# A change to a kernel

A Trainium2 kernel in Tile. Each change is traced through the code before it is run; then its result is given, and at the end why.

## The inputs

From the reference program:

~~~python
D_MODEL = 1024
BATCH = 1
SEQ = 1024
DEPTH = 2
HEAD_DIM = 64
BLOCK = 128
WINDOW = 128
GRID_W = 64
A_HEADS = 6
A_KV_HEADS = 2
B_HEADS = 6
B_KV_HEADS = 2
C_HEADS = 6
C_V_DIM = 2 * HEAD_DIM
X_HEADS = 4
MEM_LEN = 256
REL_HEADS = 6
REL_BUCKETS = 32
REL_MAX_DIST = 128
ROPE_THETA = 10000.0
EPS = 1e-6
NEG_INF = -1e30
N_EVEN = (DEPTH + 1) // 2
N_ODD = DEPTH // 2
EVEN_MIX = (A_HEADS + B_HEADS + X_HEADS) * HEAD_DIM
ODD_MIX = C_HEADS * C_V_DIM + X_HEADS * HEAD_DIM
EVEN_SPLITS = (A_HEADS * HEAD_DIM, A_KV_HEADS * HEAD_DIM, A_KV_HEADS * HEAD_DIM,
               B_HEADS * HEAD_DIM, B_KV_HEADS * HEAD_DIM, B_KV_HEADS * HEAD_DIM,
               X_HEADS * HEAD_DIM, EVEN_MIX)
ODD_SPLITS = (C_HEADS * HEAD_DIM, C_HEADS * HEAD_DIM, C_HEADS * HEAD_DIM, C_HEADS * HEAD_DIM,
              C_HEADS * C_V_DIM, X_HEADS * HEAD_DIM, ODD_MIX)
EVEN_IN = sum(EVEN_SPLITS)
ODD_IN = sum(ODD_SPLITS)
kernel_name = "hybrid_window_axial_diff_encoder"
def setup_inputs(seed: int = 0) -> dict:
    key = jax.random.key(seed)
    ks = jax.random.split(key, 21)
    f32 = jnp.float32
    nrm = lambda k, shape, s: jax.random.normal(k, shape, f32) * s
    gain = lambda k, shape: 1.0 + 0.02 * jax.random.normal(k, shape, f32)
    dinv = D_MODEL ** -0.5
    return {
        "x": nrm(ks[0], (BATCH, SEQ, D_MODEL), 1.0),
        "mem": nrm(ks[1], (BATCH, MEM_LEN, D_MODEL), 1.0),
        "rel_bias": nrm(ks[2], (REL_BUCKETS, REL_HEADS), 0.5),
        "mem_norm": gain(ks[3], (D_MODEL,)),
        "final_norm": gain(ks[4], (D_MODEL,)),
        "even_norm": gain(ks[5], (N_EVEN, D_MODEL)),
        "even_w_in": nrm(ks[6], (N_EVEN, D_MODEL, EVEN_IN), dinv),
        "even_sink": nrm(ks[7], (N_EVEN, A_HEADS), 1.0),
        "even_q_norm": gain(ks[8], (N_EVEN, HEAD_DIM)),
        "even_k_norm": gain(ks[9], (N_EVEN, HEAD_DIM)),
        "even_w_mem_kv": nrm(ks[10], (N_EVEN, D_MODEL, 2 * X_HEADS * HEAD_DIM), dinv),
        "even_w_out": nrm(ks[11], (N_EVEN, EVEN_MIX, D_MODEL), EVEN_MIX ** -0.5),
        "odd_norm": gain(ks[12], (N_ODD, D_MODEL)),
        "odd_w_in": nrm(ks[13], (N_ODD, D_MODEL, ODD_IN), dinv),
        "odd_lambda_q1": nrm(ks[14], (N_ODD, HEAD_DIM), 0.1),
        "odd_lambda_k1": nrm(ks[15], (N_ODD, HEAD_DIM), 0.1),
        "odd_lambda_q2": nrm(ks[16], (N_ODD, HEAD_DIM), 0.1),
        "odd_lambda_k2": nrm(ks[17], (N_ODD, HEAD_DIM), 0.1),
        "odd_subln": gain(ks[18], (N_ODD, C_V_DIM)),
        "odd_w_mem_kv": nrm(ks[19], (N_ODD, D_MODEL, 2 * X_HEADS * HEAD_DIM), dinv),
        "odd_w_out": nrm(ks[20], (N_ODD, ODD_MIX, D_MODEL), ODD_MIX ** -0.5),
    }
def setup_inputs(seed=0):
    import zlib
    import numpy as np
    out = dict(_drawn_inputs(seed))
    spreads = {}
    factors = {'mem_norm': 8.0,
     'final_norm': 23.778,
     'even_norm': 8.0,
     'even_sink': 8.0,
     'even_q_norm': 8.0,
     'even_k_norm': 8.0,
     'odd_norm': 4.071,
     'odd_lambda_q1': 200.0,
     'odd_subln': 200.0}
    for name, (base, spread) in spreads.items():
        noise = np.random.default_rng([zlib.crc32(name.encode()), seed]).standard_normal(out[name].shape)
        drawn = base * np.exp(spread * noise) if base else spread * noise
        out[name] = __import__('jax').numpy.asarray(drawn.astype(out[name].dtype))
    for name, factor in factors.items():
        out[name] = (out[name] * factor).astype(out[name].dtype)
    return out
~~~

## The kernel

This version passes the check below. Parts that the changes do not touch are left out, as marked.

~~~python
import math
from collections import deque
from contextlib import ExitStack, nullcontext
import numpy as np
import concourse.bass as bass
import concourse.tile as tile
from concourse import mybir
from concourse.masks import make_identity
from concourse._compat import with_exitstack
F32 = mybir.dt.float32
F32R = mybir.dt.float32r
AF = mybir.ActivationFunctionType
ALU = mybir.AluOpType
AX = mybir.AxisListType
P = 128
S = 1024
D = 1024
KT = 8
TT = 8
MEM = 256
EPS = 1e-6
BIG = 3.0e38
# ... lines 23 to 28 stand in the diff
    + [("xq%d" % p, [(1280 + p * P, P)]) for p in range(2)] + [("g%d" % m, [(1536 + m * P, P)]) for m in range(8)],
    [("q%d" % h, [(64 * h, 64), (384 + 64 * h, 64)]) for h in range(6)]
    + [("k%d" % h, [(768 + 64 * h, 64), (1152 + 64 * h, 64)]) for h in range(6)]
    + [("v%d" % h, [(1536 + h * P, P)]) for h in range(6)]
# ... lines 33 to 40 stand in the diff
        self.load = load
        self.done = set()
        self.loaded = {}
        self.cur = None
        self.step = -1
    def _load(self, i):
        if i < len(self.jobs) and i not in self.loaded:
            self.loaded[i] = self.load(self.jobs[i])
# ... lines 49 to 73 left out
        for _ in range(n):
            if not self._advance():
                return
    def ensure(self, *tags):
        for t in tags:
            while t not in self.done:
                if not self._advance():
                    if t in self.done:
                        break
                    raise RuntimeError("job %s is held back at step %d" % (t, self.step))
# ... lines 84 to 88 left out
def encoder_kernel(ctx, tc, A):
    nc = tc.nc
    PSUM = bass.MemoryType.PSUM
    DRAM = bass.MemoryType.DRAM
    def pool(stack, name, side="left", space=None):
# ... lines 94 to 96 left out
    const = pool(ctx, "const")
    wp = pool(ctx, "wp")
    sm = pool(ctx, "sm")
    ps = pool(ctx, "ps", space=PSUM)
    dr = pool(ctx, "dr", space=DRAM)
    def dma(out, in_, eng=None):
        if out.dtype == F32R and in_.dtype == F32R:
            out, in_ = out.bitcast(F32), in_.bitcast(F32)
        (eng or nc.sync).dma_start(out=out, in_=in_)
    ident = const.tile([P, P], F32, name="ident")
# ... lines 107 to 116 stand in the diff
    w_in = [A["w_in0"], A["w_in1"]]
    w_mem = [A["w_mem0"], A["w_mem1"]]
# ... lines 119 to 124 stand in the diff
    def ps_s(name):
        return ps.tile([P, 1024], F32, tag="S", name=name, bufs=2)
    def ps_t(name):
# ... lines 128 to 134 stand in the diff
    def load_w(src, fast=False, after=None):
        his, los = [], []
        for kh in range(2):
            raw = wp.tile([P, 4, P], F32, tag="wr", name="wr", bufs=2)
            dma(raw, src[:, 4 * kh:4 * kh + 4, :])
            hi = wp.tile([P, 4, P], F32R, tag="wh", name="wh", bufs=4)
            lo = wp.tile([P, 4, P], F32R, tag="wl", name="wl", bufs=4)
            with (tc.issue_after(after) if after is not None else nullcontext()):
                nc.vector.tensor_copy(hi, raw)
                (nc.vector if fast else nc.gpsimd).tensor_tensor(out=lo, in0=raw, in1=hi, op=ALU.subtract)
            his.append(hi)
            los.append(lo)
# ... lines 147 to 159 stand in the diff
        pend = []
        for c0 in range(0, ntok, 512):
            n = min(512, ntok - c0)
            acc = ps_a("acc")[:, :n]
            i = 0
# ... lines 165 to 171 stand in the diff
                            pend.extend(consume(c0, n, acc))
                        elif pend:
                            pend.pop(0)()
                        yield
        while pend:
            pend.pop(0)()
            yield
    def split_to(hi, lo, src, scale=None):
        if scale is None:
            nc.scalar.copy(hi, src)
            return nc.vector.tensor_tensor(out=lo, in0=src, in1=hi, op=ALU.subtract)
        else:
            nc.scalar.activation(hi, src, AF.Identity, scale=scale)
            return nc.vector.scalar_tensor_tensor(out=lo, in0=src, scalar=scale, in1=hi,
                                           op0=ALU.mult, op1=ALU.subtract)
    def norm_tile(xt, junk):
        ss = stat("ss")
        nc.scalar.activation(junk, xt, AF.Square, accum_out=ss)
        v = stat("v")
        nc.vector.tensor_scalar(out=v, in0=ss, scalar1=1.0 / D, scalar2=EPS, op0=ALU.mult, op1=ALU.add)
        r = stat("r")
        rstd_from(r, v, 1)
        return r
    def scale_tile(xt, r):
        nc.vector.tensor_scalar(out=xt, in0=xt, scalar1=r, scalar2=None, op0=ALU.mult)
    def transpose_tile(xt, hT, t):
        hh, hl = hT
        for j in range(2):
            T = ps_t("tx")
# ... lines 201 to 205 left out
            split_to(hh[:, 4 * j:4 * j + 4, o], hl[:, 4 * j:4 * j + 4, o], Tv)
    def bcast_row(pl, row, tag, bufs=1):
        t = pl.tile([P, D], F32, tag=tag, name=tag, bufs=bufs)
        dma(t, row.partition_broadcast(P))
        return t
    class Main:
        pass
# ... lines 213 to 219 stand in the diff
        return M.pl.tile([P, 512], dt, tag="sg", name=name, bufs=M.cfg["sg"])
    def new_q(M, name):
        n, b = M.cfg["Q"]
        return M.pl.tile([P, n], F32R, tag="Q", name=name, bufs=b)
    def new_k(M, name):
        return M.pl.tile([P, 1024], F32R, tag="K", name=name, bufs=M.cfg["K"])
    def new_kl(M, name):
        return M.pl.tile([P, 1024], F32R, tag="KL", name=name, bufs=M.cfg["KL"])
    def new_v(M, name):
        return M.pl.tile([P, 8, 2, P], F32R, tag="V", name=name, bufs=M.cfg["V"])
    def q_rows(dst, dc, hi, lo, src_half, hi_half, n=512):
        s = slice(src_half * 64, src_half * 64 + 64)
        a = slice(hi_half * 64, hi_half * 64 + 64)
        b = slice(64 - hi_half * 64, 128 - hi_half * 64)
        dma(dst[a, dc:dc + n], hi[s, :n])
        dma(dst[b, dc:dc + n], lo[s, :n])
    def k_rows(dst, dc, hi, src_half, n=512):
        s = slice(src_half * 64, src_half * 64 + 64)
        dma(dst[0:64, dc:dc + n], hi[s, :n])
        dma(dst[64:128, dc:dc + n], hi[s, :n])
    def v_consume(M, c0, n, acc, put):
        raw = sg(M, "vraw", F32)[:, :n]
# ... lines 242 to 260 left out
        def c(c0, n, acc):
            nc.scalar.activation(gt[:, c0:c0 + n], acc, AF.Silu)
            return []
        return c
    def new_gate(M):
        return M.pl.tile([P, S], F32, tag="gy", name="gy", bufs=M.cfg["gy"])
    def y_evac(M, acc, gt, hr, c0, n=256):
# ... lines 268 to 273 left out
    def run_steps(steps, jobs, hooks=None):
# ... lines 275 to 307 left out
    class Step:
# ... lines 309 to 311 left out
        fill = 0
    def qk(ps_ap, qt, qc, kh, kl, kvh, ks, n):
        r = slice(kvh * 64, kvh * 64 + 64)
        nc.tensor.matmul(ps_ap, qt[:, qc:qc + P], kh[:, ks:ks + n], start=True, stop=False)
        nc.tensor.matmul(ps_ap, qt[r, qc:qc + P], kl[r, ks:ks + n], start=False, stop=True)
# ... lines 317 to 324 stand in the diff
            if st.sub == 0:
                st.grp["pt"] = new_pt(M)
            h, lo = st.grp["pt"]
            for j in range(2):
                T = ps_t("te")
# ... lines 330 to 338 left out
            def c(c0, n, acc):
                hi = sg(M)
                nc.scalar.copy(hi[:, :n], acc)
                nc.vector.tensor_tensor(out=X["kl"][:, p, :], in0=acc, in1=hi[:, :n], op=ALU.subtract)
                for h in range(2):
                    k_rows(X["kh"][:, 2 * p + h, :], 0, hi, h, n)
                return []
# ... lines 346 to 356 left out
        steps = []
        for qb in range(8):
# ... lines 359 to 416 left out
    hl = r1.tile([P, KT, S], F32R, name="hl0")
    hT = (hh, hl)
    M = open_main(right, "right", 0)
    att = ExitStack()
    M.at = pool(att, "att0", "right")
    M.ebufs = 3
    top_stack = ExitStack()
    top = pool(top_stack, "top", "right")
    cosT = top.tile([P, S], F32, name="cosT")
    sinT = top.tile([P, S], F32, name="sinT")
    small = const.tile([P, N_SMALL], F32, name="small")
# ... lines 428 to 453 stand in the diff
            last[0] = split_to(hh[:, k, c], hl[:, k, c], T, small[:, C_GE + k:C_GE + k + 1])
    last = [None]
    def job(jobs, tag, src, run, after=-1):
        jobs.append(dict(tag=tag, src=src, run=run, after=after))
    fast = [True, None]
    ld = lambda j: load_w(j["src"], fast[0], fast[1])
# ... lines 460 to 495 stand in the diff
        return consume
    Bq = [None] * 6
    B = {}
    Aq = [None] * 6
    Ak = {}
    Xq = [None] * 4
    gates = {}
    def bk_dst(c0, f):
# ... lines 504 to 524 stand in the diff
            split_to(hi, lo, acc, -0.125)
            for h in range(2):
                g = 2 * p + h
                if Qs[g] is None:
                    Qs[g] = new_q(M, "q")
                q_rows(Qs[g], c0, hi, lo, h, hi_half(g))
            return []
        return c
    def ak_consume(c0, n, acc):
# ... lines 534 to 536 left out
        hi = sg(M)
        nc.scalar.copy(hi, acc)
        nc.vector.tensor_tensor(out=Ak["kl"][:, c0:c0 + 512], in0=acc, in1=hi, op=ALU.subtract)
# ... lines 540 to 542 left out
    def v_job(store, full):
        def run(w):
            store["v"] = new_v(M, "v")
            put = (put_v_full if full else put_v_kv)(store["v"])
            yield from proj_job(w, hT, S, lambda c0, n, acc: v_consume(M, c0, n, acc, put))
        return run
    def gate_job(m):
        def run(w):
            gates[m] = new_gate(M)
            yield from proj_job(w, hT, S, gate_consume(gates[m]))
# ... lines 553 to 572 stand in the diff
    gt(0, 7)
    add(0, jl, "bk", lambda w: proj_job(w, hT, S, rope_job(1, bk_dst)))
# ... lines 575 to 602 stand in the diff
            T = ps_t("tm")
        Tk = T[:, (k % 2) * 256:(k % 2) * 256 + 256]
# ... lines 605 to 625 stand in the diff
    nc.vector.tensor_copy(vs, vp[0:6, :])
    dma(vec_d, vs)
    dma(skew_d, bass.AP(vec_d.tensor, vec_d.offset, [[512, 6], [0, P], [1, 512]]))
# ... lines 629 to 635 stand in the diff
    le = const.tile([P, 2], F32, name="le")
    nc.scalar.activation(le, ls, AF.Exp)
    nlam = const.tile([P, 1], F32, name="nlam")
    nc.vector.tensor_scalar(out=nlam, in0=le[:, 1:2], scalar1=le[:, 0:1], scalar2=-LAM_INIT,
                            op0=ALU.subtract, op1=ALU.add)
    gs = const.tile([P, 1], F32, name="gs")
    nc.vector.tensor_scalar(out=gs, in0=gsub, scalar1=1.0 - LAM_INIT, scalar2=None, op0=ALU.mult)
    jobs.ensure("m3", "g7")
    fast[0] = False
    def skew_src(h):
        return bass.AP(skew_d.tensor, skew_d.offset + h * P * 512 + 127, [[511, P], [1, 384]])
# ... lines 647 to 662 stand in the diff
                       j * 512, 512)
                mn = stat("mn")
                nc.vector.tensor_reduce(out=mn, in_=Sp, op=ALU.min, axis=AX.X)
                et = new_e(M)
                z = stat("z")
# ... lines 668 to 674 stand in the diff
            if st.sub == 1:
                def s3(h=h, qb=qb, grp=grp):
                    ph, pl_ = grp["pt"]
                    acc = ps_a("ob")[:, :256]
                    n = 0
                    for kt in range(8):
                        for pt in (ph, pl_):
                            nc.tensor.matmul(acc, B["v"][:, kt, h // 3, :], pt[:, kt, :],
                                             start=(n == 0), stop=(n == 15))
# ... lines 684 to 717 stand in the diff
                z = stat("z2", 2)
                for j in range(2):
                    qb = 2 * p + j
                    lo, hi = max(0, qb - 1) * P, min(8, qb + 2) * P
                    c = lo - (qb - 1) * P
                    n = hi - lo
                    qk(Sp[:, j, c:c + n], Aq[h], qb * P, Ak["k"][h // 3], Ak["kl"], h // 3, lo, n)
                    nc.vector.tensor_tensor_reduce(out=et[:, j, c:c + n], in0=Sp[:, j, c:c + n],
                                                   in1=abias[h][:, c:c + n], scale=1.0,
                                                   scalar=nsink[:, h:h + 1], op0=ALU.add, op1=ALU.min,
                                                   accum_out=mn[:, j:j + 1])
                    nc.scalar.activation(et[:, j, c:c + n], et[:, j, c:c + n], AF.Exp,
                                         bias=mn[:, j:j + 1], scale=-1.0, accum_out=z[:, j:j + 1])
                es = stat("es", 2)
                nc.scalar.activation(es, mn, AF.Exp, bias=sinkb[:, h:h + 1], scale=1.0)
                nc.vector.tensor_tensor(out=z, in0=z, in1=es, op=ALU.add)
                rz = stat("rz2", 2)
                nc.vector.reciprocal(rz, z)
                for j in range(2):
# ... lines 737 to 748 stand in the diff
                    T = ps_t("ta")
                    for r in range(r0, r1_):
                        nc.tensor.transpose(T[:, r * P:(r + 1) * P], e[0][:, j, r * P:(r + 1) * P], ident)
                    Tv = T.rearrange("p (k c) -> p k c", k=4)[:, r0:r1_, :]
                    o = slice(j * P, j * P + P)
                    split_to(ph[:, j + r0:j + r1_, o], pl_[:, j + r0:j + r1_, o], Tv)
            st.s2 = s2
            def s3(h=h, p=p, grp=grp):
                ph, pl_ = grp["pt"]
                acc = ps_a("oa")[:, :256]
                seq = [(1, 0, 256), (2, 0, 256)]
# ... lines 760 to 764 left out
                for s, c, w in seq:
                    for pt in (ph, pl_):
                        nc.tensor.matmul(acc[:, c:c + w], Ak["v"][:, 2 * p - 1 + s, h // 3, :],
                                         pt[:, s, c:c + w], start=(n == 0), stop=(n == 2 * len(seq) - 1),
                                         skip_group_check=True)
# ... lines 770 to 780 stand in the diff
        if top_stack is not None and "bq2" in jobs.done and "topped" not in abias:
            top_stack.close()
            abias["topped"] = True
        if "g2" in jobs.done:
# ... lines 785 to 791 stand in the diff
    jobs.drain()
    top_stack.close()
    att.close()
    right.close()
    def out_proj(l, hT_next, stack):
        op = pool(stack, "op%d" % l, "right" if l == 0 else "left")
        if wpool[0] is None:
            (left if l == 0 else right).close()
            wpool[0] = pool(left if l == 0 else right, "wo%d" % l, "left" if l == 0 else "right")
        gb = bcast_row(op, A["odd_norm"][0] if l == 0 else A["final_norm"], "gb")
        while len(wout) < 16:
# ... lines 803 to 862 stand in the diff
    hh1 = r2.tile([P, KT, S], F32R, name="hh1")
    hl1 = r2.tile([P, KT, S], F32R, name="hl1")
# ... lines 865 to 870 left out
    hT = (hh1, hl1)
    M = open_main(left, "left", 1)
    M.at = M.pl
    M.ebufs = 4
    jl = []
    C = [dict() for _ in range(6)]
    gates = {}
# ... lines 878 to 882 left out
            def c(c0, n, acc):
                hi = sg(M)
                nc.scalar.copy(hi, acc)
                nc.vector.tensor_tensor(out=C[h]["kl"][:, c0:c0 + 512], in0=acc, in1=hi, op=ALU.subtract)
                for m in range(2):
                    k_rows(C[h]["k"][m], c0, hi, m)
                return []
            yield from proj_job(w, hT, S, c)
        return run
    def half_q(store, p, hi_half):
        def c(c0, n, acc):
            hi, lo = sg(M), sg(M)
            split_to(hi, lo, acc, -0.125)
            for m in range(2):
                q = new_q(M, "cq")
                store[(2 * p + m, c0 // 512)] = q
                q_rows(q, 0, hi, lo, m, hi_half(m))
# ... lines 900 to 910 stand in the diff
    for p in range(2):
        add(1, jl, "xq%d" % p, lambda w, p=p: proj_job(w, hT, S, half_q(Xq1, p, lambda m: m)))
    for tag, src, run in mem_jobs(M, 1, memT, X):
        job(jl, tag, src, run)
    gt(1, 6)
    gt(1, 7)
# ... lines 917 to 923 left out
    jobs = Jobs(jl, ld)
# ... lines 925 to 933 left out
    steps = x_steps(M, X, gates, 3, lambda h, qb: (Xq1[(h, qb // 4)], (qb % 4) * P), (ysc[1][0], ysc[1][1]))
    for st in steps:
        st.need = ("xq0", "xq1", "m3")
    for h in range(6):
        for qb in range(8):
# ... lines 939 to 988 left out
                    sq = M.pl.tile([P, 256], F32, tag="sq", name="sqc", bufs=2)
# ... lines 990 to 1021 left out
            steps.append(st)
    def hooks1(i):
        if "g5" in jobs.done:
# ... lines 1025 to 1031 stand in the diff
    jobs.drain()
    left.close()
    st1 = ExitStack()
# ... lines 1035 to 1037 left out
_INS = ["x", "mem", "rel_bias", "final_norm", "odd_norm"]
def _tiled(w, pieces):
    t = np.concatenate([w[:, c:c + n] for c, n in pieces], axis=1)
    return t.reshape(8, P, P).transpose(1, 0, 2)
def _layout(inputs):
    g = {k: np.asarray(v) for k, v in inputs.items()}
# ... lines 1044 to 1058 stand in the diff
def _constants():
    inv = (1.0 / (np.float32(10000.0) ** (np.arange(0, 32, 2, dtype=np.float32) / np.float32(32)))).astype(np.float32)
    t = np.arange(S)
    row = (t // 64).astype(np.float32)
# ... lines 1063 to 1074 stand in the diff
    large = 8 + (np.log(nf / np.float32(8)) / np.float32(math.log(16.0)) * np.float32(8)).astype(np.int32)
    large = np.minimum(large, 15)
    b = np.where(rel > 0, 16, 0) + np.where(n < 8, n, large)
    onehot = (np.arange(32)[:, None] == b[None, :]).astype(np.float32)
    r = np.arange(384)[None, :] - 128 - np.arange(128)[:, None]
    mask = np.where(np.abs(r) <= 128, 0.0, 1e30).astype(np.float32)
    return dict(cosT=cosT, sinT=sinT, onehot=onehot, mask=mask)
# ... lines 1082 to 1094 left out
~~~

## The check

Each version is built for the chip and then run in the instruction-level simulator with its race detector on. The run must end, and the outputs must be finite and agree with the reference within bounds. A version can fail by a data race, a semaphore race, a deadlock, NaN or inf, wrong values, a read of memory that it has not written, or a refusal by the build. The simulator fills memory that was never written with NaN and refuses most reads of bytes that still belong to an earlier tile. Tile gives a tile its slot at its first write; tiles of one tag take their slots in the order in which the code first writes them, while other ready work may be reordered; a deadlock over slots is found when the kernel is built.

## Change 1, to the kernel above

~~~diff
--- before.py
+++ after.py
@@ -23,6 +23,7 @@
 LAM_INIT = 0.8 - 0.6 * math.exp(-0.3 * 1)
 TOEP = 1920
 XPOS = (0, 2, 1, 3)
+EARLY = (6, 7)
 TILES = (
     [("aq%d" % p, [(p * P, P)]) for p in range(3)] + [("ak", [(384, P)]), ("av", [(512, P)])]
     + [("bq%d" % p, [(640 + p * P, P)]) for p in range(3)] + [("bk", [(1024, P)]), ("bv", [(1152, P)])]
@@ -33,8 +34,21 @@
     + [("xq%d" % p, [(2304 + p * P, P)]) for p in range(2)] + [("g%d" % m, [(2560 + m * P, P)]) for m in range(8)],
 )
 TIDX = [{n: i for i, (n, _) in enumerate(t)} for t in TILES]
-KORD = ((6, 7, 3, 4, 5, 0, 1, 2), (6, 7, 0, 1, 2, 3, 4, 5))
-C_SINK, C_FAR, C_LAM, C_QN, C_KN, C_SUB, C_GE, C_GM, N_SMALL = 0, 6, 18, 274, 275, 276, 277, 285, 293
+KORD = ((6, 7, 3, 0, 4, 1, 2, 5), (6, 7, 0, 1, 2, 3, 4, 5))
+C_SINK, C_FAR, C_QN, C_KN, C_SUB, C_GE, C_GM, C_BLK, N_SMALL = 0, 6, 18, 19, 20, 21, 29, 37, 39
+ALL = np.arange(P)
+ROPE = ALL.reshape(2, 2, 2, 16).transpose(2, 1, 3, 0).reshape(P)
+class Halves:
+    def __init__(self, tiles):
+        self.tiles = tiles
+    def __getitem__(self, idx):
+        p, k, c = idx
+        if isinstance(k, slice):
+            t = k.start // 4
+            k = slice(k.start - 4 * t, k.stop - 4 * t)
+        else:
+            t, k = divmod(k, 4)
+        return self.tiles[t][p, k, c]
 class Jobs:
     def __init__(self, jobs, load):
         self.jobs = jobs
@@ -107,10 +121,6 @@
     make_identity(nc, ident)
     ones2 = const.tile([P, 2], F32, name="ones2")
     nc.vector.memset(ones2, 1.0)
-    blk2 = const.tile([P, 2], F32, name="blk2")
-    nc.vector.memset(blk2, 0.0)
-    nc.vector.memset(blk2[0:64, 0:1], 1.0)
-    nc.vector.memset(blk2[64:128, 1:2], 1.0)
     nhalf = const.tile([P, 16], F32, name="nhalf")
     nc.vector.memset(nhalf, -0.5)
     x_d, out_d = A["x"][0], A["out"][0]
@@ -119,6 +129,8 @@
     w_out = [A["w_out0"], A["w_out1"]]
     ysc = [dr.tile([8, P, S], F32, name="ysc%d" % l) for l in range(2)]
     x1sc = dr.tile([S, D], F32, name="x1sc")
+    bq_d = [dr.tile([P, S], F32R, name="bq_d%d" % h) for h in range(6)]
+    aq_d = [dr.tile([P, S], F32R, name="aq_d%d" % h) for h in range(6)]
     memT_d = [dr.tile([P, KT, MEM], F32R, name="memT%d" % i) for i in range(2)]
     vec_d = dr.tile([6, 512], F32, name="vec_d")
     skew_d = dr.tile([6, P, 512], F32, name="skew_d")
@@ -128,7 +140,7 @@
         return ps.tile([P, 512], F32, tag="T", name=name, bufs=2)
     def ps_a(name):
         return ps.tile([P, 512], F32, tag="A", name=name, bufs=2)
-    def stat(name, n=1, bufs=4):
+    def stat(name, n=1, bufs=3):
         return sm.tile([P, n], F32, tag=name, name=name, bufs=bufs)
     def rstd_from(dst, var, n):
         nc.gpsimd.tensor_tensor(out=dst, in0=var, in1=nhalf[:, :n], op=ALU.pow)
@@ -147,13 +159,17 @@
         return his, los
     def load_wout(l, i, pl):
         nh, k = divmod(i, 8)
-        raw = wp.tile([P, 512], F32, tag="wr", name="wor", bufs=2)
+        tag, bufs = (("wr", 2), ("wh", 4), ("wl", 4))[(0, 1, 2, 1, 2)[i % 5]]
+        raw = wp.tile([P, 512], F32, tag=tag, name="wor", bufs=bufs)
         dma(raw, w_out[l][KORD[l][k], :, nh * 512:(nh + 1) * 512])
         hi = pl.tile([P, 512], F32R, tag="woh", name="woh", bufs=16)
         lo = pl.tile([P, 512], F32R, tag="wol", name="wol", bufs=16)
         nc.scalar.copy(hi, raw)
-        nc.gpsimd.tensor_tensor(out=lo, in0=raw, in1=hi, op=ALU.subtract)
+        (nc.gpsimd if i % 2 else nc.vector).tensor_tensor(out=lo, in0=raw, in1=hi, op=ALU.subtract)
         return hi, lo
+    lastmm = [None]
+    def after_fill():
+        return tc.issue_after(lastmm[0].ins) if lastmm[0] is not None else nullcontext()
     def proj_job(w, hT, ntok, consume):
         hh, hl = hT
         his, los = w
@@ -165,7 +181,7 @@
             for k in range(KT):
                 wh, wl = his[k // 4][:, k % 4, :], los[k // 4][:, k % 4, :]
                 for a, b in ((wh, hh), (wh, hl), (wl, hh)):
-                    nc.tensor.matmul(acc, a, b[:, k, c0:c0 + n], start=(i == 0), stop=(i == 23))
+                    lastmm[0] = nc.tensor.matmul(acc, a, b[:, k, c0:c0 + n], start=(i == 0), stop=(i == 23))
                     i += 1
                     if i % 8 == 0:
                         if i == 24:
@@ -213,7 +229,7 @@
     def open_main(stack, side, l):
         M = Main()
         M.pl = pool(stack, "main%d" % l, side)
-        M.cfg = (dict(Q=(1024, 8), K=2, KL=1, V=2, gy=2, sg=5) if l == 0
+        M.cfg = (dict(Q=(1024, 4), K=4, KL=2, V=2, gy=4, sg=3) if l == 0
                  else dict(Q=(512, 6), K=4, KL=2, V=2, gy=2, sg=3))
         return M
     def sg(M, name="sg", dt=F32R):
@@ -317,8 +333,8 @@
     def new_e(M):
         return M.at.tile([P, 1024], F32, tag="e", name="e", bufs=M.ebufs)
     def new_pt(M):
-        h = M.at.tile([P, 8, 256], F32R, tag="PTh", name="PTh", bufs=1)
-        lo = M.at.tile([P, 8, 256], F32R, tag="PTl", name="PTl", bufs=1)
+        h, lo = (Halves([M.at.tile([P, 4, 256], F32R, tag="PT%s%d" % (c, j), name="PT" + c, bufs=1)
+                         for j in range(2)]) for c in "hl")
         return h, lo
     def dense_s2(M, e, st):
         def f():
@@ -428,26 +444,23 @@
     dma(small, A["small"])
     sinkb = small[:, C_SINK:C_SINK + 6]
     gsub = small[:, C_SUB:C_SUB + 1]
+    blk2 = small[:, C_BLK:C_BLK + 2]
     xts = []
     for t in range(TT):
-        xt = M.pl.tile([P, D], F32, tag="Q", name="xt", bufs=8)
+        xt = M.pl.tile([P, D], F32, tag=("Q", "K")[t // 4], name="xt", bufs=4)
         xts.append(xt)
     def load_x(t):
-        dma(xts[t], x_d[t * P:(t + 1) * P, :], nc.sync if t % 2 == 0 else nc.scalar)
+        dma(xts[t], x_d[t * P:(t + 1) * P, :])
     memt = M.pl.tile([P, 2, D], F32, tag="V", name="memt", bufs=2)
-    for t in range(4):
-        load_x(t)
-    for t in range(2):
-        dma(memt[:, t, :], A["mem"][0, t * P:(t + 1) * P, :], nc.scalar)
-    for t in range(4, 8):
-        load_x(t)
     def x_half(th):
         ts = range(4 * th, 4 * th + 4)
         for t in ts:
-            r = norm_tile(xts[t], ps_s("junk"))
+            r = norm_tile(xts[t], new_e(M))
             scale_tile(xts[t], r)
         for k in range(KT):
-            T = ps_t("tx")
+            if k % 3 == 0:
+                T2 = ps_s("tx2")
+            T = ps_t("tx") if k % 3 == 2 else T2[:, (k % 3) * 512:(k % 3) * 512 + 512]
             for i, t in enumerate(ts):
                 nc.tensor.transpose(T[:, i * P:(i + 1) * P], xts[t][:, k * P:(k + 1) * P], ident)
             c = slice(th * 512, th * 512 + 512)
@@ -460,36 +473,36 @@
     def rope_job(idx, dst):
         gcol = gq if idx == 0 else small[:, C_KN:C_KN + 1]
         def consume(c0, n, acc):
-            qg, sq, rot = sg(M, "qg", F32), sg(M, "sq", F32), sg(M, "rot", F32)
+            qg, rot = (top.tile([P, 512], F32, tag=n_, name=n_, bufs=1) for n_ in ("qg", "rot"))
+            sq = sg(M, "sq", F32)
+            nc.scalar.activation(sq, acc, AF.Square)
             nc.scalar.activation(qg, acc, AF.Identity, scale=gcol)
-            nc.scalar.activation(sq, acc, AF.Square)
-            for b in range(4):
-                o = b * 32
-                dma(rot[o:o + 16, :], qg[o + 16:o + 32, :])
-                dma(rot[o + 16:o + 32, :], qg[o:o + 16, :])
+            for a, b in ((slice(0, 64), slice(64, 128)), (slice(64, 128), slice(0, 64))):
+                nc.scalar.activation(rot[a, :], acc[b, :], AF.Identity, scale=gcol[b, :])
             cs = slice(c0, c0 + 512)
+            nc.gpsimd.tensor_tensor(out=qg, in0=qg, in1=cosT[:, cs], op=ALU.mult)
+            nc.gpsimd.tensor_tensor(out=rot, in0=rot, in1=sinT[:, cs], op=ALU.mult)
             st = {}
             def d1():
                 T = ps_t("ssq")
-                for i in range(4):
-                    nc.tensor.matmul(T[:, 2 * i:2 * i + 2], sq[:, i * P:(i + 1) * P], blk2,
-                                     start=True, stop=True)
+                with after_fill():
+                    for i in range(4):
+                        nc.tensor.matmul(T[:, 2 * i:2 * i + 2], sq[:, i * P:(i + 1) * P], blk2,
+                                         start=True, stop=True)
                 v = stat("v8", 8, 2)
                 nc.vector.tensor_scalar(out=v, in0=T[:, 0:8], scalar1=1.0 / 64, scalar2=EPS,
                                         op0=ALU.mult, op1=ALU.add)
                 r = stat("r8", 8, 2)
                 rstd_from(r, v, 8)
-                st["r"] = r
-                nc.gpsimd.tensor_tensor(out=qg, in0=qg, in1=cosT[:, cs], op=ALU.mult)
-                nc.gpsimd.tensor_tensor(out=rot, in0=rot, in1=sinT[:, cs], op=ALU.mult)
+                R = st["R"] = sg(M, "rr", F32)
+                nc.scalar.copy(R.rearrange("p (t d h) -> p t h d", t=4, h=2),
+                               r.rearrange("p (t h) -> p t h", h=2).unsqueeze(3).to_broadcast([P, 4, 2, 64]))
                 nc.vector.tensor_tensor(out=qg, in0=qg, in1=rot, op=ALU.add)
             def d2():
                 T = ps_t("rbc")
-                rv = st["r"].rearrange("p (t h) -> p t h", h=2)
-                nc.scalar.copy(sq.rearrange("p (t h d) -> p t h d", t=4, h=2),
-                               rv.unsqueeze(3).to_broadcast([P, 4, 2, 64]))
-                for i in range(4):
-                    nc.tensor.transpose(T[:, i * P:(i + 1) * P], sq[:, i * P:(i + 1) * P], ident)
+                with after_fill():
+                    for i in range(4):
+                        nc.tensor.transpose(T[:, i * P:(i + 1) * P], st["R"][:, i * P:(i + 1) * P], ident)
                 nc.vector.tensor_tensor(out=rot, in0=qg, in1=T, op=ALU.mult)
                 dst(c0, rot)
             return [d1, lambda: None, d2]
@@ -504,21 +517,35 @@
         if "k" not in B:
             B["k"] = [new_k(M, "bk0"), new_k(M, "bk1")]
             B["kl"] = new_kl(M, "bkl")
-        hi = sg(M)
-        nc.scalar.copy(hi, f)
-        nc.vector.tensor_tensor(out=B["kl"][:, c0:c0 + 512], in0=f, in1=hi, op=ALU.subtract)
+        hi, lo = sg(M), sg(M)
+        split_to(hi, lo, f)
+        c = slice(c0, c0 + 512)
         for h in range(2):
-            k_rows(B["k"][h], c0, hi, h)
+            dma(B["k"][h][0:64, c], hi[h::2, :])
+            dma(B["k"][h][64:128, c], hi[h::2, :])
+            dma(B["kl"][64 * h:64 * h + 64, c], lo[h::2, :])
     def bq_dst(p):
         def f_(c0, f):
             hi, lo = sg(M), sg(M)
             split_to(hi, lo, f)
+            c = slice(c0, c0 + 512)
             for h in range(2):
                 g = 2 * p + h
-                if Bq[g] is None:
-                    Bq[g] = new_q(M, "bq")
-                q_rows(Bq[g], c0, hi, lo, h, g // 3)
+                a = 64 * (g // 3)
+                dma(bq_d[g][a:a + 64, c], hi[h::2, :])
+                dma(bq_d[g][64 - a:128 - a, c], lo[h::2, :])
         return f_
+    def load_q(store, src, h):
+        store[h] = new_q(M, "q")
+        dma(store[h], src[h])
+    def aq_consume(p):
+        def c(c0, n, acc):
+            hi, lo = sg(M), sg(M)
+            split_to(hi, lo, acc, -0.125)
+            for h in range(2):
+                q_rows(aq_d[2 * p + h], c0, hi, lo, h, (2 * p + h) // 3)
+            return []
+        return c
     def q_consume(Qs, p, hi_half):
         def c(c0, n, acc):
             hi, lo = sg(M), sg(M)
@@ -553,20 +580,26 @@
         return run
     X = {}
     jl = []
-    NX, NB, NA = 8, 48, 24
+    NX = 8
+    seq = [("B", 0, qb) for qb in range(8)]
+    bs = [("B", h, qb) for h in range(1, 6) for qb in range(8)]
+    as_ = [("A", h, p) for h in range(6) for p in range(4)]
+    for i in range(4):
+        for c in "BBABBABBABBABBAA":
+            seq.append((as_ if c == "A" else bs).pop(0))
+    def last_step(kind, h):
+        return max(i for i, x in enumerate(seq) if x[:2] == (kind, h))
     def add(l, jl, tag, run, after=-1):
         job(jl, tag, w_in[l][TIDX[l][tag]], run, after)
     def aq(p, after):
-        add(0, jl, "aq%d" % p, lambda w: proj_job(w, hT, S, q_consume(Aq, p, lambda g: g // 3)), after)
+        add(0, jl, "aq%d" % p, lambda w: proj_job(w, hT, S, aq_consume(p)), after)
     def bq(p, after):
         add(0, jl, "bq%d" % p, lambda w: proj_job(w, hT, S, rope_job(0, bq_dst(p))), after)
     def gt(l, m, after=-1):
         add(l, jl, "g%d" % m, gate_job(m), after)
     for p in range(2):
         add(0, jl, "xq%d" % p, lambda w, p=p: proj_job(w, hT, S, q_consume(Xq, p, lambda g: g % 2)))
-    mem_h = M.at.tile([P, KT, MEM], F32R, tag="PTh", name="mem_h", bufs=1)
-    mem_l = M.at.tile([P, KT, MEM], F32R, tag="PTl", name="mem_l", bufs=1)
-    memT = (mem_h, mem_l)
+    memT = mem_h, mem_l = new_pt(M)
     for tag, src, run in mem_jobs(M, 0, memT, X):
         job(jl, tag, src, run)
     gt(0, 6)
@@ -575,28 +608,37 @@
     bq(0, -1)
     add(0, jl, "bv", v_job(B, False))
     bq(1, -1)
-    bq(2, NX)
-    gt(0, 3, NX + 1)
-    add(0, jl, "av", v_job(Ak, False), NX + 1)
-    gt(0, 4, NX + 1)
-    aq(0, NX + 14)
-    gt(0, 5, NX + 20)
-    aq(1, NX + 17)
-    gt(0, 0, NX + 20)
-    aq(2, NX + 33)
-    add(0, jl, "ak", lambda w: proj_job(w, hT, S, ak_consume), NX + NB)
-    gt(0, 1, NX + NB + 2)
-    gt(0, 2, NX + NB + 11)
+    bq(2, -1)
+    gt(0, 3, 1)
+    add(0, jl, "ak", lambda w: proj_job(w, hT, S, ak_consume), NX)
+    add(0, jl, "av", v_job(Ak, False), NX)
+    aq(0, NX)
+    gt(0, 0, NX)
+    aq(1, NX)
+    gt(0, 4, NX + 2)
+    gt(0, 1, NX + 4)
+    aq(2, NX)
+    gt(0, 5, NX + last_step("B", 1) + 2)
+    gt(0, 2, NX + last_step("A", 1) + 2)
     jobs = Jobs(jl, ld)
     gq = const.tile([P, 1], F32, name="gq")
     nc.vector.tensor_scalar(out=gq, in0=small[:, C_QN:C_QN + 1], scalar1=-0.125, scalar2=None, op0=ALU.mult)
     nsink = const.tile([P, 6], F32, name="nsink")
     nc.vector.tensor_scalar(out=nsink, in0=sinkb, scalar1=-1.0, scalar2=None, op0=ALU.mult)
+    for t in range(4):
+        load_x(t)
     x_half(0)
     fast[1] = last[0].ins
     jobs._load(0)
+    for t in range(4, 8):
+        load_x(t)
+    x_half(1)
+    fast[1] = None
+    jobs._load(1)
     for t in range(2):
-        r = norm_tile(memt[:, t, :], ps_s("junk"))
+        dma(memt[:, t, :], A["mem"][0, t * P:(t + 1) * P, :])
+    for t in range(2):
+        r = norm_tile(memt[:, t, :], new_e(M))
         scale_tile(memt[:, t, :], r)
     for k in range(KT):
         if k % 2 == 0:
@@ -605,21 +647,20 @@
         for t in range(2):
             nc.tensor.transpose(Tk[:, t * P:(t + 1) * P], memt[:, t, k * P:(k + 1) * P], ident)
         split_to(mem_h[:, k, :], mem_l[:, k, :], Tk, small[:, C_GM + k:C_GM + k + 1])
-    x_half(1)
-    fast[1] = None
     X["kh"] = M.at.tile([P, 4, MEM], F32R, tag="e", name="xkh", bufs=3)
-    X["kl"] = top.tile([P, 2, MEM], F32R, name="xkl")
+    X["kl"] = M.pl.tile([P, 2, MEM], F32R, tag="KL", name="xkl", bufs=2)
     X["v"] = M.pl.tile([P, 2, 4, P], F32R, tag="V", name="xv", bufs=2)
-    dma(cosT, A["cosT"], nc.gpsimd)
-    dma(sinT, A["sinT"], nc.gpsimd)
+    dma(cosT, A["cosT"])
+    dma(sinT, A["sinT"])
     jobs.ensure("xq1")
-    dma(memT_d[0], mem_h)
-    dma(memT_d[1], mem_l)
+    for i in range(2):
+        for j in range(2):
+            dma(memT_d[i][:, 4 * j:4 * j + 4, :], memT[i].tiles[j])
     tab = const.tile([32, 6], F32, name="tab")
-    dma(tab, A["rel_bias"], nc.gpsimd)
+    dma(tab, A["rel_bias"])
     nc.vector.tensor_scalar(out=tab, in0=tab, scalar1=-1.0, scalar2=None, op0=ALU.mult)
     oh = sg(M, "oh", F32)[:32, :]
-    dma(oh, A["onehot"], nc.gpsimd)
+    dma(oh, A["onehot"])
     vp = ps_t("vp")
     nc.tensor.matmul(vp[0:6, :], tab, oh, start=True, stop=True)
     vs = sg(M, "vs", F32)[:6, :]
@@ -629,7 +670,8 @@
     far = const.tile([P, 2, 6], F32, name="far")
     nc.vector.tensor_scalar(out=far, in0=small[:, C_FAR:C_FAR + 12].rearrange("p (a b) -> p a b", a=2), scalar1=-1.0, scalar2=None, op0=ALU.mult)
     lp = sg(M, "lp", F32)[:, :128].rearrange("p (a b) -> p a b", a=2)
-    lamt = small[:, C_LAM:C_LAM + 256].rearrange("p (a b) -> p a b", a=4)
+    lamt = sg(M, "lamt", F32)[:, :256].rearrange("p (a b) -> p a b", a=4)
+    dma(lamt, A["lam"])
     nc.vector.tensor_tensor(out=lp, in0=lamt[:, 0::2, :], in1=lamt[:, 1::2, :], op=ALU.mult)
     ls = const.tile([P, 2], F32, name="ls")
     nc.vector.tensor_reduce(out=ls, in_=lp, op=ALU.add, axis=AX.X)
@@ -647,16 +689,30 @@
     steps = x_steps(M, X, gates, 3, lambda h, qb: (Xq[h], qb * P), (ysc[0][0], ysc[0][1]))
     for st in steps:
         st.need = ("xq0", "xq1", "m3")
-    for h in range(6):
-        for qb in range(8):
+    last_x = steps[7].s1
+    def x7():
+        last_x()
+        jobs.ensure("bq0")
+        load_q(Bq, bq_d, 0)
+    steps[7].s1 = x7
+    bgrp = {}
+    if True:
+        def b_step(h, qb):
             st = Step()
             st.sub = qb % 2
-            st.fill = 1
+            st.fill = 3 if h == 0 else 1
             if st.sub == 0:
-                grp = {}
-            st.grp = grp
+                bgrp["g"] = {}
+            grp = st.grp = bgrp["g"]
             e = [None]
             def s1(h=h, qb=qb, e=e):
+                if qb == 2 and h < 5:
+                    jobs.ensure("bq%d" % ((h + 1) // 2))
+                    load_q(Bq, bq_d, h + 1)
+                if h == 1 and qb == 0:
+                    jobs.ensure("aq0", "bq2")
+                    load_q(Aq, aq_d, 0)
+                    a_bias(0)
                 Sp = ps_s("sb")
                 for j in range(2):
                     qk(Sp[:, j * 512:(j + 1) * 512], Bq[h], qb * P, B["k"][h // 3], B["kl"], h // 3,
@@ -668,7 +724,7 @@
                 nc.scalar.activation(et, Sp, AF.Exp, bias=mn, scale=-1.0, accum_out=z)
                 rz = stat("rz")
                 nc.vector.reciprocal(rz, z)
-                nc.vector.tensor_scalar(out=et, in0=et, scalar1=rz, scalar2=None, op0=ALU.mult)
+                nc.gpsimd.tensor_tensor(out=et, in0=et, in1=rz.to_broadcast([P, 1024]), op=ALU.mult)
                 e[0] = et
             st.s1 = s1
             st.s2 = dense_s2(M, e, st)
@@ -684,34 +740,35 @@
                             n += 1
                     y_evac(M, acc, gates[3 + h // 2], h % 2, (qb - 1) * P)
                     if h % 2 == 1 and qb == 7:
-                        dma(ysc[0][2 + h // 2], gates[3 + h // 2])
+                        dma(ysc[0][KORD[0].index(3 + h // 2)], gates[3 + h // 2])
                 st.s3 = s3
                 st.need3 = ("bv", "g%d" % (3 + h // 2))
             st.need = ("bk", "bq%d" % (h // 2))
-            steps.append(st)
+            return st
     abias = {}
     def a_bias(h):
         if "mask" not in abias:
             ab = pool(top_stack, "ab", "right")
             mask = ab.tile([P, 384], F32, name="mask")
-            dma(mask, A["mask"], nc.gpsimd)
+            dma(mask, A["mask"])
             abias["mask"], abias["pool"] = mask, ab
         mask = abias["mask"]
         t = abias["pool"].tile([P, 384], F32, tag="ab", name="ab", bufs=2)
         dma(t, skew_src(h))
         nc.gpsimd.tensor_tensor(out=t, in0=t, in1=mask, op=ALU.add)
         abias[h] = t
-    for h in range(6):
-        for p in range(4):
+    if True:
+        def a_step(h, p):
             st = Step()
             st.fill = 1
             grp = {}
             e = [None]
             def s1(h=h, p=p, e=e):
-                if p == 0 and h == 0:
-                    a_bias(0)
                 if p == 1 and h < 5:
                     a_bias(h + 1)
+                if p == 3 and h < 5:
+                    jobs.ensure("aq%d" % ((h + 1) // 2))
+                    load_q(Aq, aq_d, h + 1)
                 Sp = ps_s("sa").rearrange("p (j c) -> p j c", j=2)
                 et = M.at.tile([P, 2, 384], F32, tag="e", name="ea", bufs=3)
                 mn = stat("mn2", 2)
@@ -737,12 +794,13 @@
                     qb = 2 * p + j
                     lo, hi = max(0, qb - 1) * P, min(8, qb + 2) * P
                     c = lo - (qb - 1) * P
-                    nc.vector.tensor_scalar(out=et[:, j, c:c + hi - lo], in0=et[:, j, c:c + hi - lo],
-                                            scalar1=rz[:, j:j + 1], scalar2=None, op0=ALU.mult)
+                    ej = et[:, j, c:c + hi - lo]
+                    nc.gpsimd.tensor_tensor(out=ej, in0=ej, in1=rz[:, j:j + 1].to_broadcast([P, hi - lo]), op=ALU.mult)
                 e[0] = et
             st.s1 = s1
             def s2(p=p, e=e, grp=grp):
-                ph, pl_ = grp["pt"] = new_pt(M)
+                ph, pl_ = grp["pt"] = [M.at.tile([P, 4, 256], F32R, tag="PT%s%d" % (c, p % 2), name="PTa", bufs=1)
+                                       for c in "hl"]
                 for j in range(2):
                     qb = 2 * p + j
                     r0, r1_ = (1 if qb == 0 else 0), (2 if qb == 7 else 3)
@@ -770,11 +828,13 @@
                         n += 1
                 y_evac(M, acc, gates[h // 2], h % 2, p * 256)
                 if h % 2 == 1 and p == 3:
-                    dma(ysc[0][5 + h // 2], gates[h // 2])
+                    dma(ysc[0][KORD[0].index(h // 2)], gates[h // 2])
             st.s3 = s3
             st.need = ("ak", "av", "aq%d" % (h // 2))
             st.need3 = ("g%d" % (h // 2),)
-            steps.append(st)
+            return st
+    for kind, h, i in seq:
+        steps.append((b_step if kind == "B" else a_step)(h, i))
     wout = {}
     wpool = [None]
     def hooks0(i):
@@ -785,7 +845,7 @@
             if wpool[0] is None:
                 left.close()
                 wpool[0] = pool(left, "wo0", "left")
-            for _ in range(3):
+            for _ in range(4):
                 if len(wout) < 16:
                     wout[len(wout)] = load_wout(0, len(wout), wpool[0])
     run_steps(steps, jobs, hooks0)
@@ -803,60 +863,78 @@
             wout[len(wout)] = load_wout(l, len(wout), wpool[0])
         ysv = ysc[l].rearrange("m p (t c) -> t p m c", c=P)
         src = x_d if l == 0 else x1sc
-        def ld(t):
-            yr = op.tile([P, 8, P], F32, tag="yr", name="yr", bufs=2)
-            for a, b in ((0, 7), (7, 8)):
-                dma(yr[:, a:b, :], ysv[t][:, a:b, :])
+        ne = EARLY[l]
+        def chunk(t):
+            his, los = [], []
+            for kh in range(2):
+                raw = wp.tile([P, 4, P], F32, tag="wr", name="yr", bufs=2)
+                hi = wp.tile([P, 4, P], F32R, tag="wh", name="yh", bufs=4)
+                lo = wp.tile([P, 4, P], F32R, tag="wl", name="yl", bufs=4)
+                for a, b in (((0, 4),), ((4, ne), (ne, 8)))[kh]:
+                    o = slice(a - 4 * kh, b - 4 * kh)
+                    dma(raw[:, o, :], ysv[t][:, a:b, :])
+                    nc.scalar.copy(hi[:, o, :], raw[:, o, :])
+                    nc.vector.tensor_tensor(out=lo[:, o, :], in0=raw[:, o, :], in1=hi[:, o, :],
+                                            op=ALU.subtract)
+                his.append(hi)
+                los.append(lo)
+            return his, los
+        def xres(t):
             xr = op.tile([P, D], F32, tag="xr", name="xr", bufs=2)
             dma(xr, src[t * P:(t + 1) * P, :])
-            return yr, xr
-        def split(yr):
-            yh = op.tile([P, 8, P], F32R, tag="yh", name="yh", bufs=2)
-            yl = op.tile([P, 8, P], F32R, tag="yl", name="yl", bufs=2)
-            for a, b in ((0, 7), (7, 8)):
-                nc.scalar.copy(yh[:, a:b, :], yr[:, a:b, :])
-                nc.vector.tensor_tensor(out=yl[:, a:b, :], in0=yr[:, a:b, :], in1=yh[:, a:b, :],
-                                        op=ALU.subtract)
-            return yh, yl
-        def mm(acc, yh, yl, ks):
+            return xr
+        def mm(acc, ch, ks):
             for nh in range(2):
                 for k in ks:
+                    yh, yl = ch[0][k // 4][:, k % 4, :], ch[1][k // 4][:, k % 4, :]
                     wh, wl = wout[nh * 8 + k]
                     for n, (a, b) in enumerate(((yh, wh), (yh, wl), (yl, wh))):
-                        nc.tensor.matmul(acc[:, nh * 512:(nh + 1) * 512], a[:, k, :], b,
+                        nc.tensor.matmul(acc[:, nh * 512:(nh + 1) * 512], a, b,
                                          start=(k == 0 and n == 0), stop=(k == 7 and n == 2))
         pend = None
-        lds = [ld(0), ld(1)]
-        spl = [(split(yr), xr) for yr, xr in lds]
+        chs = [chunk(0), chunk(1)]
         accs = {}
         for t in range(2):
             accs[t] = ps_s("po")
-            mm(accs[t], *spl[t][0], range(7))
+            mm(accs[t], chs[t], range(ne))
+        xrs = {0: xres(0), 1: xres(1)}
         for t in range(TT):
-            (yh, yl), xr = spl[t]
+            xr = xrs[t]
             if t < 2:
                 acc = accs[t]
-                mm(acc, yh, yl, [7])
+                mm(acc, chs[t], range(ne, 8))
             else:
                 acc = ps_s("po")
-                mm(acc, yh, yl, range(8))
+                mm(acc, chs[t], range(8))
             if t + 2 < TT:
-                yr, xr2 = ld(t + 2)
-                spl.append((split(yr), xr2))
+                chs.append(chunk(t + 2))
+                xrs[t + 2] = xres(t + 2)
             if pend is not None:
                 transpose_tile(pend[0], hT_next, pend[1])
                 pend = None
             x1 = op.tile([P, D], F32, tag="x1", name="x1", bufs=2)
-            nc.vector.tensor_tensor(out=x1, in0=acc, in1=xr, op=ALU.add)
-            if l == 0:
-                dma(x1sc[t * P:(t + 1) * P, :], x1)
             xs = op.tile([P, D], F32, tag="xs", name="xs", bufs=2)
-            r = norm_tile(x1, xs)
-            nc.vector.scalar_tensor_tensor(out=xs, in0=x1, scalar=r, in1=gb, op0=ALU.mult, op1=ALU.mult)
+            nh = 2 if t == TT - 1 else 1
+            hs = [slice(i * D // nh, (i + 1) * D // nh) for i in range(nh)]
+            ss = stat("ssn", 2)
+            for i, h in enumerate(hs):
+                nc.vector.tensor_tensor(out=x1[:, h], in0=acc[:, h], in1=xr[:, h], op=ALU.add)
+                nc.scalar.activation(xs[:, h], x1[:, h], AF.Square, accum_out=ss[:, i:i + 1])
+                if l == 0:
+                    dma(x1sc[t * P:(t + 1) * P, h], x1[:, h])
+            if nh == 2:
+                nc.vector.tensor_tensor(out=ss[:, 0:1], in0=ss[:, 0:1], in1=ss[:, 1:2], op=ALU.add)
+            v = stat("v")
+            nc.vector.tensor_scalar(out=v, in0=ss[:, 0:1], scalar1=1.0 / D, scalar2=EPS, op0=ALU.mult, op1=ALU.add)
+            r = stat("r")
+            rstd_from(r, v, 1)
+            for h in hs:
+                nc.vector.scalar_tensor_tensor(out=xs[:, h], in0=x1[:, h], scalar=r, in1=gb[:, h],
+                                               op0=ALU.mult, op1=ALU.mult)
+                if l == 1:
+                    dma(out_d[t * P:(t + 1) * P, h], xs[:, h])
             if l == 0:
                 pend = (xs, t)
-            else:
-                dma(out_d[t * P:(t + 1) * P, :], xs)
         if pend is not None:
             transpose_tile(pend[0], hT_next, pend[1])
     r2 = pool(right, "r2", "right")
@@ -900,11 +978,10 @@
             return []
         return c
     X = {}
-    mem_h = M.pl.tile([P, KT, MEM], F32R, tag="PTh", name="mem_h1", bufs=1)
-    mem_l = M.pl.tile([P, KT, MEM], F32R, tag="PTl", name="mem_l1", bufs=1)
-    memT = (mem_h, mem_l)
-    dma(mem_h, memT_d[0])
-    dma(mem_l, memT_d[1])
+    memT = new_pt(M)
+    for i in range(2):
+        for j in range(2):
+            dma(memT[i].tiles[j], memT_d[i][:, 4 * j:4 * j + 4, :])
     X["kh"] = M.pl.tile([P, 4, MEM], F32R, tag="K", name="xkh1", bufs=M.cfg["K"])
     X["kl"] = M.pl.tile([P, 2, MEM], F32R, tag="KL", name="xkl1", bufs=M.cfg["KL"])
     X["v"] = M.pl.tile([P, 2, 4, P], F32R, tag="V", name="xv1", bufs=M.cfg["V"])
@@ -1025,7 +1102,7 @@
             if wpool[0] is None:
                 right.close()
                 wpool[0] = pool(right, "wo1", "right")
-            for _ in range(3):
+            for _ in range(4):
                 if len(wout) < 16:
                     wout[len(wout)] = load_wout(1, len(wout), wpool[0])
     run_steps(steps, jobs, hooks1)
@@ -1044,15 +1121,18 @@
     out = {n: np.ascontiguousarray(g[n]) for n in _INS}
     for l, nm in enumerate(("even", "odd")):
         w = g[nm + "_w_in"][0]
-        out["w_in%d" % l] = np.ascontiguousarray(np.stack([_tiled(w, p) for _, p in TILES[l]]))
+        out["w_in%d" % l] = np.ascontiguousarray(
+            np.stack([_tiled(w, p)[:, :, ROPE if n[:2] in ("bq", "bk") else ALL] for n, p in TILES[l]]))
         w = g[nm + "_w_mem_kv"][0]
         out["w_mem%d" % l] = np.ascontiguousarray(np.stack([_tiled(w, [(i * P, P)]) for i in range(4)]))
         out["w_out%d" % l] = np.ascontiguousarray(g[nm + "_w_out"][0].reshape(8, P, D))
     row = lambda v: np.broadcast_to(v.reshape(1, -1), (P, v.size))
     cols = [row(g["even_sink"][0]), row(g["rel_bias"][15]), row(g["rel_bias"][31])]
-    cols += [row(g["odd_lambda_" + n][0]) for n in ("q1", "k1", "q2", "k2")]
-    cols += [np.tile(g["even_q_norm"][0], 2)[:, None], np.tile(g["even_k_norm"][0], 2)[:, None],
-             g["odd_subln"][0][:, None], g["even_norm"][0].reshape(8, P).T, g["mem_norm"].reshape(8, P).T]
+    lam = [row(g["odd_lambda_" + n][0]) for n in ("q1", "k1", "q2", "k2")]
+    out["lam"] = np.ascontiguousarray(np.stack(lam, axis=1))
+    cols += [np.tile(g["even_q_norm"][0], 2)[ROPE, None], np.tile(g["even_k_norm"][0], 2)[ROPE, None],
+             g["odd_subln"][0][:, None], g["even_norm"][0].reshape(8, P).T, g["mem_norm"].reshape(8, P).T,
+             np.stack([1 - np.arange(P) % 2, np.arange(P) % 2], axis=1).astype(np.float32)]
     out["small"] = np.ascontiguousarray(np.concatenate(cols, axis=1))
     out.update(_constants())
     return out
@@ -1063,12 +1143,11 @@
     col = (t % 64).astype(np.float32)
     cosT = np.zeros((P, S), np.float32)
     sinT = np.zeros((P, S), np.float32)
-    for d in range(64):
-        half, pair, j = d // 32, (d % 32) // 16, d % 16
-        ang = ((row if half == 0 else col) * inv[j]).astype(np.float32)
-        for h in range(2):
-            cosT[h * 64 + d] = np.cos(ang)
-            sinT[h * 64 + d] = np.sin(ang) * (-1.0 if pair == 0 else 1.0)
+    for i, c in enumerate(ROPE):
+        d = c % 64
+        ang = ((row if d < 32 else col) * inv[d % 16]).astype(np.float32)
+        cosT[i] = np.cos(ang)
+        sinT[i] = np.sin(ang) * (-1.0 if i < 64 else 1.0)
     rel = np.arange(-255, 257)
     n = np.abs(rel)
     nf = np.maximum(n, 1).astype(np.float32)
~~~

### Trace

1. Hunks in order.
- Constants: `EARLY`, `KORD[0]=(6,7,3,0,4,1,2,5)`, `C_BLK=37`, `N_SMALL=39`, `ROPE`, `Halves`.
- `blk2` moves into `small`; new DRAM tiles `bq_d`, `aq_d`; `stat` has 3 bufs.
- `load_wout` spreads raws over `wr/wh/wl`; `lastmm` and `after_fill` order PE work.
- Layer 0 slots: Q 8→4, K 2→4, KL 1→2, gy 2→4, sg 5→3. PT splits into four tags.
- Input loads, `x_half` banks and junk tiles change.
- `rope_job`, the bk/bq/aq destinations and `load_q` are rewritten.
- Jobs and the A/B steps interleave.
- mem tiles, `lam`, GpSimd scaling, `out_proj` chunks and the host layout change.

2. ROPE order. `ALL.reshape(2,2,2,16)` has axes head, half, pair, j, and the transpose gives position i = 64·pair + 32·half + 2·j + head. i=0 is column 0, i=1 is column 64, i=64 is column 16, i=127 is column 127. Does the half swap reach the right partner? `rot[a,:]` from `acc[b,:]` pairs i with i±64: same head, half and j, other pair. The sign is -1 for `i < 64`, which is pair 0. `gcol[b,:]` lies on the input's partitions and the host permutes the gains with `[ROPE, None]`. The rotation agrees with the old one.

3. Head sums. Column 0 of the block is `1 - arange % 2`, so even rows are head 0. `T[:, 2i:2i+2]` gives token × head. R is laid out as t, d, h, so after the transpose row f carries `r[f % 2]`, matching i % 2. The columns of `small` are 6+12+1+1+1+8+8+2 = 39, with BLK at 37. That equals `N_SMALL`.

4. Row destinations. `hi[h::2,:]` is 64 rows, partition step in dim 0 only, which is the axis the Trainium skill's DMA page says carries partitions. q and k share the order within a head. Query hi goes to `a=64*(g//3)` and lo to `64-a`, as `q_rows` did; `kl` rows 64h hold head h. `qk` multiplies all 128 rows by `kh`, then the hi half by `kl`. The product is unchanged.

5. One-buffer `qg` and `rot`. After chunk 0, pend is [d1, noop, d2]. Chunk 1 pops d1 at i=8 and the noop at i=16; at i=24 it calls consume with d2 still pending. So the new `qg` is written in the code before d2 reads the old one. Is this a cycle? d2 needs `st["R"]`, a T bank, old `qg` and `rot`, plus the final chunk 1 matmul through `after_fill`; that matmul needs nothing from the new `qg`. `dst` needs two sg tiles. The three slots are sq, R and sq', and sq' is written before the blocked `qg'`. hi takes sq's slot after d1, and lo takes R's after the transposes. Then `rot` is freed, and `qg'` and `rot'` go. Other ready work may pass the blocked write, so no cycle closes. Next come R' and hi', lo', each after an earlier sg release by matmul or DMA.

6. Q slots: four. X takes four. `x7` calls `last_x()` first and then loads Bq[0], so its slot waits on reads already emitted. Bq[1] loads at step 10, Aq[0] at step 16 (`h == 1 and qb == 0`), Bq[2] at h=1, qb=2. Later, a B load meets live B[h], A[a], and perhaps A[a+1]: three plus one. An A load meets A[a], B[h], B[h+1]: three plus one. The last loads are h=5. Both 512-column halves of the DRAM tile are written before each load, since `ensure` finishes the job.

7. K, KL, V. K: x tiles 4–7 are gone after `x_half(1)`; then bk0, bk1 and two A keys fit four. KL: xkl, bkl, and A's kl reuses xkl after step 7's s1. V: `av` reuses xv, read by the s3 of step 7. `av` is allowed from NX, one step earlier than before. Can it be written in the code ahead of that s3? It follows bv, bq1, bq2, g3 and ak in the list. `run_steps` and the X fill count are left out, so the exact step cannot be fixed; from `bq0` at step 7, bv through ak is over thirty advances at three per B step, which puts av well after step 9.

8. gy: four slots. Order g6, g7, g3, g0, g4, g1, g5, g2. g4 and g1 wait for NX+2 and NX+4, when the X gates are leaving. g5 waits for `last_step("B",1)+2`: B's eighth is pattern position 10, sequence index 18. g2 waits for the last A head 1 step, index 29. The first B head 4 step is index 46 and the first A head 4 step is index 54. No need meets a held job. The 16-letter pattern holds 10 B and 6 A, four times: 40 and 24, exactly the lists.

9. `top_stack`. `a_bias(0)` at step 16 opens `ab` there. Would a later `topped` close destroy it? g3 is needed by the first B s3 and follows bq2, so the hook closes `top` before step 16. Rope temporaries are finished by then.

10. PT. BB always covers an even and an odd qb, so an A step never splits a pair. A tiles are `[P,4,256]` and s runs 0..3. `Halves` maps int k by divmod and a slice 4..8 to tile 1, 0..4. The body of `dense_s2` is partly left out.

11. Outputs. Slots: gate 3→2, 0→3, 4→4, 1→5, 2→6, 5→7; the weights use the same `KORD`. Chunks read (0,4),(4,6),(6,8) in layer 0 and (0,4),(4,7),(7,8) in layer 1. `start` is at k=0 and `stop` at k=7, in S tiles held throughout. `ss[:,1:2]` is read only when `nh == 2`, after its write.

12. Space, layer 0: r1 65536; wp 4096+8192+8192=20480; e, PT and `yt` 12288+16384+2048=30720; main 16384+16384+8192+16384+16384+6144=79872; top 8192+4096=12288. Sum 208896. Const tiles come to about 1 KiB and stats about 1.9 KiB, near 211900 against about 212800. It fits.

13. Legality. The new GpSimd operands (`et`, `rz`, `qg`, `cosT`) are all SBUF. The scalar engine reads PSUM partitions 64–127 and writes SBUF 0–63; starts are 0 and 64. `wh` and `wl` slots serve 2 KiB F32 raws, the same bytes. `lam` is [P,4,64], loaded before the product; its DRAM declaration is left out.

14. Nothing met leads to a failure. The riskiest access is the second `qg` write on one buffer, closed by d2's operands all being free of it and by `sq` being written first. The remaining doubt is slot order in unseen `run_steps` lines and the stepped-partition transfers. The forecast is that the version passes.

Verdict before the run: it passes the check (chance of passing: 77 in 100).

### Result

The version passed the check.

## Why change 1 passed

A near version produced NaN or inf:

~~~text
NonfiniteError: bq_d0_81 has 131072 nan elements, 100%
~~~

From that version to this one:

~~~diff
--- before.py
+++ after.py
@@ -690,5 +690,10 @@
     for st in steps:
         st.need = ("xq0", "xq1", "m3")
-    load_q(Bq, bq_d, 0)
+    last_x = steps[7].s1
+    def x7():
+        last_x()
+        jobs.ensure("bq0")
+        load_q(Bq, bq_d, 0)
+    steps[7].s1 = x7
     bgrp = {}
     if True:
@@ -703,5 +708,10 @@
             def s1(h=h, qb=qb, e=e):
                 if qb == 2 and h < 5:
+                    jobs.ensure("bq%d" % ((h + 1) // 2))
                     load_q(Bq, bq_d, h + 1)
+                if h == 1 and qb == 0:
+                    jobs.ensure("aq0", "bq2")
+                    load_q(Aq, aq_d, 0)
+                    a_bias(0)
                 Sp = ps_s("sb")
                 for j in range(2):
@@ -755,7 +765,4 @@
             e = [None]
             def s1(h=h, p=p, e=e):
-                if p == 0 and h == 0:
-                    a_bias(0)
-                    load_q(Aq, aq_d, 0)
                 if p == 1 and h < 5:
                     a_bias(h + 1)
~~~

The rebuilt query path goes through DRAM: `bq_dst` writes `bq_d[g]` while a job is being traced, and `load_q` reads the whole `[P, S]` tile back. Tile orders a read only behind writes already in the code, so the read must be issued after the job has been emitted.

Here `x7` keeps that order. It calls `last_x()`, then `jobs.ensure("bq0")`, then `load_q(Bq, bq_d, 0)`. The later loads do the same with `jobs.ensure("bq%d" % ((h + 1) // 2))` and `jobs.ensure("aq0", "bq2")`.

The near version called `load_q(Bq, bq_d, 0)` while the step list was being built, before `run_steps`, when only jobs up to `xq1`, `m3` and `g7` had been ensured. `bq0` stands later in the list, so nothing had written the tile. The message names it: `bq_d0_81`, 131072 NaN elements, which is 128 × 1024, the whole of it.

The deciding rule, that unwritten memory holds NaN, comes from the check's text; the writer's place comes from the code. On a chip such a load would fetch whatever DRAM held (not run). The near version's later `Bq` loads and its `Aq[0]` load had no `ensure` directly before them either; its other `Aq` loads already had one, since the diff leaves those lines alone. Whether the unguarded later loads would fail is not run.

The trace in hindsight. The forecast was right. Step 6 decided it: it noted that each load follows an `ensure` that finishes the job. Step 14 nevertheless named the `qg` write as the riskiest access.

Step 7 is false at "over thirty advances at three per B step". The first B `s3` carries `st.need3 = ("bv", "g%d" % (3 + h // 2))`, so the rest of `bq1`, then `bq2` and `g3`, are pulled in bulk. Only `ak`, about six advances, is left to the fills before `av`.

Steps 7, 9 and 10 leaned on left-out lines of `run_steps` or `dense_s2`. The pass settles the doubt over slot order, and that over the `hi[h::2, :]` transfers in the simulator only.

To carry over. When a change routes a tile through DRAM and the writer is a job emitted lazily by a scheduler, check for every reload that the call forcing that job's emission stands before it in traced order, including reloads placed outside the step functions.
